# A change to a kernel

A Trainium2 kernel in Tile. Each change is traced through the code before it is run; then its result is given, and at the end why.

## The inputs

From the reference program:

~~~python
D_MODEL = 1024
BATCH = 1
SEQ = 256
DEPTH = 1
GRID_W = 64
CTX_LEN = 256
MLA_HEADS = 8
MLA_Q_RANK = 256
MLA_KV_RANK = 256
MLA_NOPE = 64
MLA_ROPE = 32
MLA_V = 64
MLA_SCALE = (MLA_NOPE + MLA_ROPE) ** -0.5
Q_BLOCK = 128
RET_HEADS = 4
RET_DK = 128
RET_DV = 128
RET_CHUNK = 128
D_FF = 2816
CONV_WIDTH = 3
ROPE_BASE = 10000.0
EPS = 1e-6
MLA_WIDTH = MLA_HEADS * MLA_V
RET_WIDTH = RET_HEADS * RET_DV
MIX_WIDTH = MLA_WIDTH + RET_WIDTH
IN_SIZES = (MLA_Q_RANK, MLA_KV_RANK, MLA_ROPE, RET_HEADS * RET_DK, RET_HEADS * RET_DK, RET_WIDTH, RET_WIDTH)
IN_SPLITS = tuple(int(v) for v in np.cumsum(IN_SIZES)[:-1])
IN_COLS = int(sum(IN_SIZES))
CHUNK = 64
D_MIX = D_MODEL
SWA_HEAD_DIM = 64
SWA_HEADS = (D_MIX // 2) // SWA_HEAD_DIM
SWA_KV_HEADS = 2
SWA_WIDTH = SWA_HEADS * SWA_HEAD_DIM
SWA_KV_WIDTH = SWA_KV_HEADS * SWA_HEAD_DIM
WINDOW = 128
WINDOW_CHUNKS = WINDOW // CHUNK
HGRN_HEAD_DIM = 128
HGRN_WIDTH = D_MIX - SWA_WIDTH
D_IN = sum(IN_SIZES_2)
MEM_LEN = 256
def setup_inputs(seed=0):
    out = dict(first_inputs(seed))
    for name, value in second_inputs(seed + 1).items():
        if name != "x":
            out[name + "_2"] = value
    return out
def setup_inputs(seed=0):
    import zlib
    import numpy as np
    out = dict(_drawn_inputs(seed))
    spreads = {}
    factors = {'g_norm1': 7.161,
     'g_q': 8.0,
     'g_kv': 8.0,
     'g_ret': 8.0,
     'g_norm2': 6.408,
     'conv_b': 6.005,
     'sinks_2': 64.0,
     'hgrn_lb_2': 5.966}
    for name, (base, spread) in spreads.items():
        noise = np.random.default_rng([zlib.crc32(name.encode()), seed]).standard_normal(out[name].shape)
        drawn = base * np.exp(spread * noise) if base else spread * noise
        out[name] = __import__('jax').numpy.asarray(drawn.astype(out[name].dtype))
    for name, factor in factors.items():
        out[name] = (out[name] * factor).astype(out[name].dtype)
    return out
~~~

## The kernel

This version passes the check below. Parts that the changes do not touch are left out, as marked.

~~~python
import math
from contextlib import ExitStack
import numpy as np
import concourse.bass as bass
import concourse.tile as tile
from concourse import mybir
F32 = mybir.dt.float32
F32R = mybir.dt.float32r
BF16 = mybir.dt.bfloat16
U32 = mybir.dt.uint32
AF = mybir.ActivationFunctionType
ALU = mybir.AluOpType
AX = mybir.AxisListType
PSUM = bass.MemoryType.PSUM
P = 128
T = 256
D = 1024
KD = D // P
FF = 2816
KF = FF // P
EPS = 1e-6
LAG = 6
FM_COLS = {}
# ... lines 24 to 29 left out
NFM = _o
ROW_COLS = {}
_o = 0
for _n, _w in (("g_ret", 512), ("onorm", 128), ("sinks", 8), ("ret_decay", 8), ("g_final", 1024),
               ("g_mix_post", 1024), ("g_x_post", 1024), ("g_ffn_post", 1024), ("b_ada", 6144)):
    ROW_COLS[_n] = (_o, _o + _w)
    _o += _w
NROW = _o
CST = {}
_o = 0
for _n, _w in (("ident", 128), ("mcos", 64), ("msin", 64), ("rcos", 128), ("rsin", 256), ("wexp", 4),
               ("rpos", 384), ("rneg", 384), ("ipos", 256)):
    CST[_n] = (_o, _o + _w)
    _o += _w
NCST1 = _o
NC1 = CST["rpos"][0]
CST2 = {}
_o = 0
for _n, _w in (("causal", 128), ("swa", 256)):
    CST2[_n] = (_o, _o + _w)
    _o += _w
NCST2 = _o
def body(tc, A, out):
    nc = tc.nc
    es = ExitStack()
    with es:
        _body(nc, tc, A, out, es)
def _body(nc, tc, A, out, es):
    pool = lambda name, bufs=1, **kw: es.enter_context(tc.tile_pool(name=name, bufs=bufs, **kw))
    cp = pool("cp")
    ps = pool("ps", space=PSUM)
    sm = pool("sm", bufs=6)
    per = pool("per")
    def acc_tile():
        return ps.tile([P, 512], F32, tag="acc", name="acc", bufs=4)
    def tr_tile():
        return ps.tile([P, 512], F32, tag="tr", name="tr", bufs=2)
    def at_tile():
        return ps.tile([P, 512], F32, tag="at", name="at", bufs=2)
    def small(w=1, tag="sm", bufs=None):
        kw = {} if bufs is None else {"bufs": bufs}
        return sm.tile([P, w], F32, tag=f"{tag}{w}", name=f"{tag}{w}", **kw)
    fm = cp.tile([P, NFM], F32, name="fm")
    nc.sync.dma_start(fm, A["fm"])
    FM = lambda n, i=None: (fm[:, FM_COLS[n][0]:FM_COLS[n][1]] if i is None
                            else fm[:, FM_COLS[n][0] + i:FM_COLS[n][0] + i + 1])
    def bc_row(dst, name, a=0, b=None):
        o, e = ROW_COLS[name]
        e = e if b is None else o + b
        o = o + a
        nc.sync.dma_start(dst, A["rows"][0:1, o:e].broadcast_to([P, e - o]))
    mhalf = cp.tile([P, 8], F32, name="mhalf")
    nc.vector.memset(mhalf, -0.5)
    ones = cp.tile([P, P], F32, name="ones")
    nc.vector.memset(ones, 1.0)
    ident = cp.tile([P, P], F32, name="ident")
    nc.sync.dma_start(ident, A["cst1"][:, 0:128])
    junk = cp.tile([P, 512], BF16, name="junk")
    def finish_rstd(ss, n, w=1, mul=None):
        r = small(w, "rs")
        nc.gpsimd.tensor_scalar(out=r, in0=ss, scalar1=1.0 / n, scalar2=EPS, op0=ALU.mult, op1=ALU.add)
        nc.gpsimd.tensor_tensor(out=r, in0=r, in1=mhalf[:, 0:w], op=ALU.pow)
        return r
    def rms(parts, n):
        parts = [p[:, i:min(i + 512, p.shape[-1])] for p in parts for i in range(0, p.shape[-1], 512)]
        ss = small(len(parts), "ss")
        for i, a in enumerate(parts):
            w = a.shape[-1]
            nc.scalar.activation(junk[:, 0:w], a, AF.Square, accum_out=ss[:, i:i + 1])
        if len(parts) > 1:
            s1 = small(1, "ss")
            nc.vector.tensor_tensor(out=s1, in0=ss[:, 0:1], in1=ss[:, 1:2], op=ALU.add)
            ss = s1
        return finish_rstd(ss, n)
    def split_from(h, l, src):
        nc.scalar.copy(h, src)
        nc.vector.tensor_tensor(out=l, in0=src, in1=h.bitcast(F32), op=ALU.subtract)
    def transpose_split(src, dh, dl, nblk):
        for b in range(0, nblk, 4):
            m = min(4, nblk - b)
            t = tr_tile()
            for j in range(m):
                nc.tensor.transpose(t[:, j * P:(j + 1) * P], src[:, (b + j) * P:(b + j + 1) * P], ident)
            tv = t[:, 0:m * P].rearrange("p (j n) -> p j n", j=m)
            split_from(dh[:, b:b + m, :], dl[:, b:b + m, :], tv)
    class Xt:
        def __init__(self, pl, tag, nk, n, bufs):
            self.h = pl.tile([P, nk, n], F32R, tag=tag + "h", name=tag + "h", bufs=bufs)
            self.l = pl.tile([P, nk, n], F32R, tag=tag + "l", name=tag + "l", bufs=bufs)
        def half(self, t):
            return self.h[:, :, t * P:(t + 1) * P], self.l[:, :, t * P:(t + 1) * P]
    def mm3(accs, xh, xl, wh, wl, first, last):
        for i, a in enumerate(accs):
            nc.tensor.matmul(a, lhsT=xh, rhs=wh[i], start=first, stop=False)
        for i, a in enumerate(accs):
            nc.tensor.matmul(a, lhsT=xh, rhs=wl[i], start=False, stop=False)
        for i, a in enumerate(accs):
            nc.tensor.matmul(a, lhsT=xl, rhs=wh[i], start=False, stop=last)
    class Weights:
        def __init__(self, pl, nraw, nsplit):
            self.base, self.nraw, self.nsplit = pl, nraw, nsplit
            self.ext, self.next, self.n = None, 0, 0
        def extend(self, pl, nsplit):
            self.ext, self.next, self.n = pl, nsplit, 0
        def raw(self):
            return self.base.tile([P, 1024], F32, tag="raw", name="raw", bufs=self.nraw)
        def pair(self):
            n = self.n
            self.n += 1
            late = self.ext is not None and (n // self.next) % 2
            pl, tag, bufs = (self.ext, "x", self.next) if late else (self.base, "w", self.nsplit)
            return [pl.tile([P, 1024], F32R, tag=tag + c, name=tag + c, bufs=bufs) for c in "hl"]
        def unit(self, ap, nk, width, gains=None):
# ... lines 143 to 145 left out
            if nk == 1:
                nc.sync.dma_start(raw[:, 0:n], ap)
            else:
                nc.sync.dma_start(raw[:, 0:n].rearrange("p (k n) -> p k n", k=nk),
                                  ap.rearrange("(k p) n -> p k n", p=P))
            if gains is None:
                nc.scalar.copy(wh[:, 0:n], raw[:, 0:n])
                nc.vector.tensor_tensor(out=wl[:, 0:n], in0=raw[:, 0:n], in1=wh[:, 0:n].bitcast(F32),
                                        op=ALU.subtract)
            else:
                for k in range(nk):
                    s = slice(k * width, (k + 1) * width)
                    nc.scalar.activation(wh[:, s], raw[:, s], AF.Copy, scale=gains[k])
                    nc.vector.scalar_tensor_tensor(out=wl[:, s], in0=raw[:, s], scalar=gains[k],
                                                   in1=wh[:, s].bitcast(F32), op0=ALU.mult,
                                                   op1=ALU.subtract)
            return wh, wl
    class Unit:
        def __init__(self, W, ap, ks, width, gain=None):
            self.W, self.ap, self.ks, self.width, self.gain = W, ap, ks, width, gain
            self.t = None
        def get(self):
            if self.t is None:
                g = None if self.gain is None else [FM(self.gain, k) for k in self.ks]
                self.t = self.W().unit(self.ap, len(self.ks), self.width, g)
            return self.t
    def units_for(W, w, c0, width, K, gain=None):
        nk = max(1, min(K, 1024 // width))
        res = []
        for k in range(0, K, nk):
            res.append(Unit(W, w[k * P:(k + nk) * P, c0:c0 + width], list(range(k, k + nk)), width, gain))
        return res
    def gemm_unit(accs, xs, u, K):
        wh, wl = u.get()
        for j, k in enumerate(u.ks):
            o = j * u.width
            step = u.width if u.width <= 512 else 512
            whs = [wh[:, o + i:o + i + step] for i in range(0, u.width, step)]
            wls = [wl[:, o + i:o + i + step] for i in range(0, u.width, step)]
            mm3(accs, xs[0][:, k, :], xs[1][:, k, :], whs, wls, k == 0, k == K - 1)
    xr = [per.tile([P, D], F32, name=f"xr{t}") for t in range(2)]
    KV = lambda shape, dt=F32: per.tile(list(shape), dt, tag="kv", name="kv", bufs=4)
    kTm = [KV((P, 4, T)) for _ in range(2)]
    vm = [KV((P, D)) for _ in range(2)]
    A2 = per.tile([P, 8], F32, name="A2")
    B2 = per.tile([P, 8], F32, name="B2")
    XT = lambda: Xt(per, "xT", 8, T, 2)
    bct = lambda: per.tile([P, D], F32, tag="bc", name="bc", bufs=2)
    WP = Weights(pool("wp"), 4, 4)
    W = lambda: WP
    silc = cp.tile([P, 8, 2], F32, name="silc")
    nc.scalar.activation(silc.rearrange("p k s -> p s k"), fm[:, 0:16].rearrange("p (s k) -> p s k", s=2), AF.Silu)
    with ExitStack() as e1:
        p1 = lambda name, bufs=1: e1.enter_context(tc.tile_pool(name=name, bufs=bufs))
        s = p1("s1")
        S8 = lambda shape=(P, 8, T), dt=F32: s.tile(list(shape), dt, tag="s8", name="s8", bufs=4)
        S4 = lambda shape=(P, 1024), dt=F32: s.tile(list(shape), dt, tag="s4", name="s4", bufs=9)
        S2 = lambda shape=(P, 512), dt=F32: s.tile(list(shape), dt, tag="s2", name="s2", bufs=5)
        S1 = lambda shape=(P, 256), dt=F32: s.tile(list(shape), dt, tag="s1k", name="s1k", bufs=4)
        c1 = s.tile([P, NC1 - 128], F32, name="c1")
        C1 = lambda n: c1[:, CST[n][0] - 128:CST[n][1] - 128]
        memr = []
        for t in range(2):
            m = S4()
            nc.sync.dma_start(m, A["mem"][t * P:(t + 1) * P, :])
            memr.append(m)
        memT_h = S8(dt=F32R)
        memT_l = S8(dt=F32R)
        for t in range(2):
            r = rms([memr[t]], D)
            mn = S4()
            nc.scalar.activation(mn, memr[t], AF.Copy, scale=r)
            transpose_split(mn, memT_h[:, :, t * P:(t + 1) * P], memT_l[:, :, t * P:(t + 1) * P], 8)
        def ada_acc(g, eng=None):
            a = S4()
            nc.gpsimd.memset(a, 0.0)
            o = ROW_COLS["b_ada"][0] + g * 1024
            nc.sync.dma_start(a[0:1, :], A["rows"][0:1, o:o + 1024])
            return a
        def ada_unit(g, k, accs):
            raw = W().raw()
            nc.sync.dma_start(raw, A["w_ada"][k * P:(k + 1) * P, g * 1024:(g + 1) * 1024])
            for a, off in accs:
                nc.vector.scalar_tensor_tensor(out=a, in0=raw, scalar=silc[:, k, off:off + 1], in1=a,
                                               op0=ALU.mult, op1=ALU.add)
        def ada_fm(acc, dst):
            for b in range(0, 8, 4):
                t = tr_tile()
                for j in range(4):
                    nc.tensor.transpose(t[:, j * P:(j + 1) * P], acc[:, (b + j) * P:(b + j + 1) * P], ident)
                nc.vector.tensor_reduce(out=dst[:, b:b + 4], in_=t.rearrange("p (j n) -> p j n", j=4),
                                        axis=AX.X, op=ALU.add)
        def ada_bc(acc, dst):
            for i in range(2):
                t = tr_tile()
                nc.tensor.matmul(t, lhsT=ones, rhs=acc[:, i * 512:(i + 1) * 512], start=True, stop=True)
                nc.scalar.copy(dst[:, i * 512:(i + 1) * 512], t)
        def scale_gain(dst, sc, gname):
            nc.vector.scalar_tensor_tensor(out=dst, in0=sc, scalar=1.0, in1=FM(gname), op0=ALU.add, op1=ALU.mult)
        acc0 = [ada_acc(0), ada_acc(0)]
        mem_steps = []
        for g in range(2):
            st = {}
            def k_step(u, i, g=g, st=st):
                if i == 0:
                    st["acc"] = [acc_tile(), acc_tile()]
                wh, wl = u.get()
                for j, k in enumerate(u.ks):
                    for wt, xt, fl in ((wh, memT_h, 0), (wh, memT_l, 1), (wl, memT_h, 2)):
                        for b in range(4):
                            nc.tensor.matmul(st["acc"][b // 2][:, (b % 2) * T:(b % 2 + 1) * T],
                                             lhsT=wt[:, j * 512 + b * P:j * 512 + (b + 1) * P],
                                             rhs=xt[:, k, :], start=k == 0 and fl == 0 and b % 2 == 0,
                                             stop=k == 7 and fl == 2, skip_group_check=True)
                if i == 3:
                    for b in range(2):
                        nc.scalar.copy(kTm[g][:, b * 2:b * 2 + 2, :],
                                       st["acc"][b].rearrange("p (j n) -> p j n", j=2))
            for i, u in enumerate(units_for(W, A["wk_x"], g * 512, 512, 8, "g_mem")):
                mem_steps.append(lambda u=u, i=i, f=k_step: f(u, i))
        for g in range(2):
            st = {}
            def v_step(u, i, g=g, st=st):
                if i == 0:
                    st["acc"] = [acc_tile(), acc_tile()]
                for t in range(2):
                    sl = slice(t * P, (t + 1) * P)
                    gemm_unit([st["acc"][t]], (memT_h[:, :, sl], memT_l[:, :, sl]), u, 8)
                    if i == 3:
                        nc.scalar.copy(vm[t][:, g * 512:(g + 1) * 512], st["acc"][t])
            for i, u in enumerate(units_for(W, A["wv_x"], g * 512, 512, 8, "g_mem")):
                mem_steps.append(lambda u=u, i=i, f=v_step: f(u, i))
        xnT = S8()
        cnT = S8()
        def norm_T(src, dst, t):
            r = rms([src], D)
            n = S4()
            nc.scalar.activation(n, src, AF.Copy, scale=r)
            for b in range(0, 8, 4):
                tt = tr_tile()
                for j in range(4):
                    nc.tensor.transpose(tt[:, j * P:(j + 1) * P], n[:, (b + j) * P:(b + j + 1) * P], ident)
                nc.scalar.copy(dst[:, b:b + 4, t * P:(t + 1) * P], tt.rearrange("p (j n) -> p j n", j=4))
        sc_ps = [at_tile() for _ in range(2)]
        def ada_pe(k):
            raw = W().raw()
            nc.sync.dma_start(raw, A["w_ada"][k * P:(k + 1) * P, 1024:2048])
            for i in range(2):
                nc.tensor.matmul(sc_ps[i][0:2, :], lhsT=silc[:, k, :], rhs=raw[:, i * 512:(i + 1) * 512],
                                 start=k == 0, stop=k == 7)
        n_mem = 0
        for i in range(16):
            if i == 3:
                for t in range(2):
                    nc.sync.dma_start(xr[t], A["x"][t * P:(t + 1) * P, :])
            if i == 6:
                ctxr = []
                for t in range(2):
                    m = S4()
                    nc.sync.dma_start(m, A["ctx"][t * P:(t + 1) * P, :])
                    ctxr.append(m)
            if i == 8:
                nc.sync.dma_start(c1, A["cst1"][:, 128:NC1])
            if i % 2 == 1:
                ada_unit(0, i // 2, [(acc0[0], 0), (acc0[1], 1)])
            else:
                ada_pe(i // 2)
            if i % 3 != 2 and n_mem < 10:
                mem_steps[n_mem]()
                n_mem += 1
            if i == 6:
                for t in range(2):
                    norm_T(xr[t], xnT, t)
            if i == 9:
                for t in range(2):
                    norm_T(ctxr[t], cnT, t)
        scr = S4((2, 1024))
        for i in range(2):
            nc.scalar.copy(scr[:, i * 512:(i + 1) * 512], sc_ps[i][0:2, :])
        sct = tr_tile()
        for k in range(8):
            nc.tensor.transpose(sct[:, 2 * k:2 * k + 2], scr[:, k * P:(k + 1) * P], ident[0:2, 0:2])
        sc1 = small(16, "sc1", 1)
        for i in range(2):
            nc.vector.tensor_tensor(out=sc1[:, i * 8:i * 8 + 8], in0=sct[:, 0:16].rearrange("p (k s) -> p k s", s=2)[:, :, i],
                                    in1=FM("b_sc1"), op=ALU.add)
        def mod_split(xnT, acc_sh, sc, nm):
            sh = small(8, "mod" + nm, 1)
            ada_fm(acc_sh, sh)
            scale_gain(sc, sc, "g_norm1")
            X = XT()
            for k in range(8):
                nc.vector.tensor_scalar(out=xnT[:, k, :], in0=xnT[:, k, :], scalar1=sc[:, k:k + 1],
                                        scalar2=sh[:, k:k + 1], op0=ALU.mult, op1=ALU.add)
                if k % 4 == 3:
                    q = slice(k - 3, k + 1)
                    split_from(X.h[:, q, :], X.l[:, q, :], xnT[:, q, :])
            return X
        hx = mod_split(xnT, acc0[0], sc1[:, 0:8], "x")
        mem_steps[10]()
        mem_steps[11]()
        hc = mod_split(cnT, acc0[1], sc1[:, 8:16], "c")
        rdec = cp.tile([P, 8], F32, name="rdec")
        bc_row(rdec, "ret_decay")
        lg = cp.tile([P, 8], F32, name="lg")
        nc.scalar.activation(lg, rdec, AF.Exp)
        nc.vector.tensor_scalar(out=lg, in0=lg, scalar1=-1.0, scalar2=None, op0=ALU.mult)
        wst = cp.tile([P, 2, 2, 4], F32, name="wst")
        for d in range(2):
            for jc in range(2):
                nc.vector.tensor_scalar(out=wst[:, d, jc, :], in0=lg[:, d * 4:d * 4 + 4],
                                        scalar1=C1("wexp")[:, d * 2 + jc:d * 2 + jc + 1], scalar2=None, op0=ALU.mult)
        nc.scalar.activation(wst, wst, AF.Exp)
        rqT = S4((P, 4, T))
        rkT = S4((P, 4, T))
        vx = S4((P, 2, 512))
        vc = S4((P, 2, 512))
        kcf = S4((P, 2, 512))
        kcb = S4((P, 2, 512))
        ada_queue = [(g, k) for g in (2, 4, 3) for k in range(8)]
        ada_cur = {}
        gt1 = bct()
        def ada_tick(n=1):
            for _ in range(n):
                if not ada_queue:
                    return
                g, k = ada_queue.pop(0)
                if k == 0:
                    ada_cur[g] = ada_acc(g)
                ada_unit(g, k, [(ada_cur[g], 0)])
                if k == 7:
                    a = ada_cur[g]
                    if g == 2:
                        ada_bc(a, gt1)
                    elif g == 3:
                        ada_fm(a, B2)
                    else:
                        ada_fm(a, A2)
                        scale_gain(A2, A2, "g_norm2")
        def proj(c0, width, toks, ticks=(1, 0)):
            us = units_for(W, A["w_in"], c0, width, 8)
            accs = [[acc_tile()] for _ in toks]
            for i, u in enumerate(us):
                for a, xs in zip(accs, toks):
                    gemm_unit([a[0][:, 0:width]], xs, u, 8)
                ada_tick(ticks[i % 2])
            return [a[0] for a in accs]
        TX = [hx.half(0), hx.half(1)]
        TC = [hc.half(0), hc.half(1)]
        def ret_rope(acc, t, dstT):
            t1 = S2()
            t2 = S2()
            av = acc.rearrange("p (h s n) -> p h s n", h=4, s=2)
            t1v = t1.rearrange("p (h s n) -> p (h s) n", h=4, s=2)
            t2v = t2.rearrange("p (h s n) -> p h s n", h=4, s=2)
            cosb = C1("rcos")[:, t * 64:(t + 1) * 64].unsqueeze(1).broadcast_to([P, 8, 64])
            nc.vector.tensor_tensor(out=t1v, in0=acc.rearrange("p (h n) -> p h n", h=8), in1=cosb, op=ALU.mult)
            for sd in range(2):
                sn = C1("rsin")[:, t * 128 + sd * 64:t * 128 + (sd + 1) * 64].unsqueeze(1).broadcast_to([P, 4, 64])
                nc.vector.tensor_tensor(out=t2v[:, :, sd, :], in0=av[:, :, 1 - sd, :], in1=sn, op=ALU.mult)
            nc.vector.tensor_tensor(out=t1, in0=t1, in1=t2, op=ALU.add)
            tt = tr_tile()
            for h in range(4):
                nc.tensor.transpose(tt[:, h * P:(h + 1) * P], t1[:, h * P:(h + 1) * P], ident)
            nc.scalar.copy(dstT[:, :, t * P:(t + 1) * P], tt.rearrange("p (h n) -> p h n", h=4))
        for i in range(12, 16):
            mem_steps[i]()
        accs = proj(544, 512, TX)
        for t in range(2):
            ret_rope(accs[t], t, rqT)
# ... lines 416 to 419 left out
        for u in us:
            wh, wl = u.get()
            k = u.ks[0]
            for t in range(2):
                xh, xl = TX[t][0][:, k, :], TX[t][1][:, k, :]
                mm3([aq[t][:, 0:256], akv[t][:, 0:288]], xh, xl, [wh[:, 0:256], wh[:, 256:544]],
                    [wl[:, 0:256], wl[:, 256:544]], k == 0, k == 7)
# ... lines 427 to 435 left out
        kpe = s.tile([P, 4, 32], F32, name="kpe")
        for t in range(2):
# ... lines 438 to 445 left out
            transpose_split(cq, cqT_h[:, :, t * P:(t + 1) * P], cqT_l[:, :, t * P:(t + 1) * P], 2)
        def rope32(dst, src, t, nh):
            cb = C1("mcos")[:, t * 32:(t + 1) * 32]
            sb = C1("msin")[:, t * 32:(t + 1) * 32]
            t1 = S1((P, nh, 32))
            t2 = S1((P, nh, 2, 2, 8))
            nc.vector.tensor_tensor(out=t1, in0=src, in1=cb.unsqueeze(1).broadcast_to([P, nh, 32]), op=ALU.mult)
            sv = src.rearrange("p h (r s e) -> p h r s e", r=2, s=2)
            sn = sb.rearrange("p (r s e) -> p r s e", r=2, s=2)
            for sd in range(2):
                nc.vector.tensor_tensor(out=t2[:, :, :, sd, :], in0=sv[:, :, :, 1 - sd, :],
                                        in1=sn[:, :, sd, :].unsqueeze(1).broadcast_to([P, nh, 2, 8]), op=ALU.mult)
            nc.vector.tensor_tensor(out=dst, in0=t1, in1=t2.rearrange("p h r s e -> p h (r s e)"), op=ALU.add)
# ... lines 459 to 520 left out
        SC = 96.0 ** -0.5
        def mla_half(t):
            o = acc_tile()
            sums = small(8, "sums")
            for h in range(8):
                sc = at_tile()
                nc.tensor.matmul(sc, lhsT=qTa[0:96, h, t * P:(t + 1) * P], rhs=kTa[h // 4][0:96, h % 4, :],
                                 start=True, stop=True)
                mx = small(1, "mx")
                nc.vector.tensor_reduce(out=mx, in_=sc, axis=AX.X, op=ALU.max)
                nc.vector.tensor_scalar(out=mx, in0=mx, scalar1=-SC, scalar2=None, op0=ALU.mult)
                pr = S2()
                nc.scalar.activation(pr, sc, AF.Exp, scale=SC, bias=mx, accum_out=sums[:, h:h + 1])
                tt = tr_tile()
                for j in range(4):
                    nc.tensor.transpose(tt[:, j * P:(j + 1) * P], pr[:, j * P:(j + 1) * P], ident)
                pT = S2()
                if h % 2:
                    nc.scalar.copy(pT, tt)
                else:
                    nc.vector.tensor_copy(pT, tt)
                for j in range(4):
# ... lines 543 to 550 left out
        mla_half(0)
        accs = proj(1056, 512, TX + TC, (2, 1))
        for t in range(2):
            ret_rope(accs[t], t, rkT)
        for t in range(2):
            for d, dst in ((0, kcf), (1, kcb)):
                nc.vector.tensor_tensor(out=dst[:, t, :].rearrange("p (h e) -> p h e", h=4),
                                        in0=accs[2 + t].rearrange("p (h e) -> p h e", h=4),
                                        in1=wst[:, d, t, :].unsqueeze(2).broadcast_to([P, 4, P]), op=ALU.mult)
        accs = proj(1568, 512, TX + TC, (2, 1))
        for t in range(2):
            nc.scalar.copy(vx[:, t, :], accs[t])
        for t in range(2):
            nc.scalar.copy(vc[:, t, :], accs[2 + t])
        mla_half(1)
        KS = 128.0 ** -0.5
        yn = S4((P, 2, 512))
        cr = S4()
        nc.sync.dma_start(cr, A["cst1"][:, NC1:NCST1])
        ipos = cr[:, 768:1024]
        ineg = S1()
        nc.vector.tensor_scalar(out=ineg, in0=ipos, scalar1=-1.0, scalar2=float(T + 1), op0=ALU.mult, op1=ALU.add)
        for h in range(4):
            hs = slice(h * P, (h + 1) * P)
            st = at_tile()
            for d, kc_ in ((0, kcf), (1, kcb)):
                for jc in range(2):
                    nc.tensor.matmul(st[:, d * P:(d + 1) * P], lhsT=kc_[:, jc, hs], rhs=vc[:, jc, hs],
                                     start=jc == 0, stop=jc == 1)
            sts = S1()
            nc.scalar.copy(sts, st[:, 0:256])
            qf = S1()
            qb = S1()
            nc.scalar.activation(qf, ipos, AF.Exp, scale=lg[:, h:h + 1])
            nc.scalar.activation(qb, ineg, AF.Exp, scale=lg[:, 4 + h:5 + h])
            nc.vector.tensor_tensor(out=qf, in0=qf, in1=rqT[:, h, :], op=ALU.mult)
            nc.vector.tensor_tensor(out=qb, in0=qb, in1=rqT[:, h, :], op=ALU.mult)
            ds_ = S2((P, 384))
            nc.vector.tensor_scalar(out=ds_, in0=cr[:, 384:768], scalar1=lg[:, 4 + h:5 + h], scalar2=None, op0=ALU.mult)
            nc.vector.scalar_tensor_tensor(out=ds_, in0=cr[:, 0:384], scalar=lg[:, h:h + 1], in1=ds_,
                                           op0=ALU.mult, op1=ALU.add)
            nc.scalar.activation(ds_, ds_, AF.Exp)
            at = at_tile()
            for jc in range(2):
                nc.tensor.matmul(at[:, jc * T:(jc + 1) * T], lhsT=rkT[:, h, jc * P:(jc + 1) * P], rhs=rqT[:, h, :],
                                 start=True, stop=True)
            aw = S2((P, 2, T))
            for jc in range(2):
                o = 128 - 128 * jc
                nc.vector.tensor_tensor(out=aw[:, jc, :], in0=at[:, jc * T:(jc + 1) * T],
# ... lines 601 to 604 left out
            for t in range(2):
                ts_ = slice(t * P, (t + 1) * P)
                y = yp[:, ts_]
                nc.tensor.matmul(y, lhsT=aw[:, 0, ts_], rhs=vx[:, 0, hs], start=True, stop=False)
                nc.tensor.matmul(y, lhsT=aw[:, 1, ts_], rhs=vx[:, 1, hs], start=False, stop=False)
                nc.tensor.matmul(y, lhsT=qf[:, ts_], rhs=sts[:, 0:P], start=False, stop=False)
                nc.tensor.matmul(y, lhsT=qb[:, ts_], rhs=sts[:, P:2 * P], start=False, stop=True)
            for t in range(2):
                nc.vector.bn_stats(out=bn[:, t * 6:t * 6 + 6], in_=yp[:, t * P:(t + 1) * P])
                nc.vector.bn_aggr(out=mv[:, t * 2:t * 2 + 2], in_=bn[:, t * 6:t * 6 + 6])
            rs = small(2, "grs", 2)
            nc.gpsimd.tensor_scalar(out=rs, in0=mv.rearrange("p (h s) -> p h s", s=2)[:, :, 1], scalar1=KS * KS,
                                    scalar2=EPS, op0=ALU.mult, op1=ALU.add)
            nc.gpsimd.tensor_tensor(out=rs, in0=rs, in1=mhalf[:, 0:2], op=ALU.pow)
            nc.gpsimd.tensor_scalar(out=rs, in0=rs, scalar1=KS, scalar2=None, op0=ALU.mult)
            for t in range(2):
                nc.vector.tensor_scalar(out=yn[:, t, hs], in0=yp[:, t * P:(t + 1) * P], scalar1=mv[:, 2 * t:2 * t + 1],
                                        scalar2=rs[:, t:t + 1], op0=ALU.subtract, op1=ALU.mult)
        gret = S2()
        bc_row(gret, "g_ret")
        accs = proj(2080, 512, TX, (0, 0))
        for t in range(2):
            gate = S2()
            nc.scalar.activation(gate, accs[t], AF.Silu)
            nc.vector.tensor_tensor(out=gate, in0=gate, in1=gret, op=ALU.mult)
            nc.vector.tensor_tensor(out=yn[:, t, :], in0=yn[:, t, :], in1=gate, op=ALU.mult)
            transpose_split(yn[:, t, :], oX.h[:, 4:8, t * P:(t + 1) * P], oX.l[:, 4:8, t * P:(t + 1) * P], 4)
        ada_tick(100)
    WP.extend(pool("wx"), 4)
    s2 = pool("s2")
    G4 = lambda shape=(P, 1024), dt=F32: s2.tile(list(shape), dt, tag="g4", name="g4", bufs=11)
    S2 = lambda shape=(P, 512), dt=F32: s2.tile(list(shape), dt, tag="t2", name="t2", bufs=3)
    c2 = s2.tile([P, NCST2], F32, name="c2")
    nc.sync.dma_start(c2, A["cst2"])
    C2 = lambda n: c2[:, CST2[n][0]:CST2[n][1]]
    shared = {}
    def once(name, f):
        if name not in shared:
            shared[name] = f()
        return shared[name]
    def drive(gens, lag):
        g0, g1 = gens
        n = 0
        live0 = live1 = True
        while live0 or live1:
            if live0:
                live0 = next(g0, "end") != "end"
            n += 1
            if live1 and (n > lag or not live0):
                live1 = next(g1, "end") != "end"
    def gemm(units, xs, K, nacc, width=512):
        accs = [acc_tile() for _ in range(nacc)]
        for u in units:
            gemm_unit([a[:, 0:width] for a in accs], xs, u, K)
            yield
        return accs
# ... lines 661 to 663 left out
    def seg1(t):
        accs = yield from gemm(wout_units, oX.half(t), 8, 2)
        for i in range(2):
            c = slice(i * 512, (i + 1) * 512)
            tmp = S2()
            nc.vector.tensor_tensor(out=tmp, in0=accs[i], in1=gt1[:, c], op=ALU.mult)
            nc.vector.tensor_tensor(out=xr[t][:, c], in0=xr[t][:, c], in1=tmp, op=ALU.add)
        r = rms([xr[t]], D)
        xn = G4()
        nc.scalar.activation(xn, xr[t], AF.Copy, scale=r)
        for b in range(0, 8, 4):
            tt = tr_tile()
            for j in range(4):
                nc.tensor.transpose(tt[:, j * P:(j + 1) * P], xn[:, (b + j) * P:(b + j + 1) * P], ident)
            hf = S2()
            for j in range(4):
                nc.vector.tensor_scalar(out=hf[:, j * P:(j + 1) * P], in0=tt[:, j * P:(j + 1) * P],
                                        scalar1=A2[:, b + j:b + j + 1], scalar2=B2[:, b + j:b + j + 1],
                                        op0=ALU.mult, op1=ALU.add)
            sl = (slice(None), slice(b, b + 4), slice(t * P, (t + 1) * P))
            split_from(h2.h[sl], h2.l[sl], hf.rearrange("p (j n) -> p j n", j=4))
        yield
        for part in range(2):
            a, = yield from gemm(up0_units[part], h2.half(t), 8, 1)
            u0 = once(f"u0{part}", lambda: G4((P, 2, 512)))
            nc.scalar.copy(u0[:, t, :], a)
    drive([seg1(0), seg1(1)], LAG)
    gt2 = bct()
    def conv_block(acc, f, dst):
        nc.scalar.activation(dst, acc, AF.Identity, scale=FM("conv1", f), bias=FM("conv_b", f))
        nc.vector.scalar_tensor_tensor(out=dst[:, 1:T], in0=acc[:, 0:T - 1], scalar=FM("conv0", f),
                                       in1=dst[:, 1:T], op0=ALU.mult, op1=ALU.add)
        nc.vector.scalar_tensor_tensor(out=dst[:, 0:T - 1], in0=acc[:, 1:T], scalar=FM("conv2", f),
                                       in1=dst[:, 0:T - 1], op0=ALU.mult, op1=ALU.add)
    def ffn_up(g):
        width = 512 if g < 5 else 256
        nb = width // P
        ya = G4((P, 4, T))
        yg = G4((P, 4, T))
        for part, dst in ((0, ya), (1, yg)):
            accs = [(tr_tile if part == 0 else at_tile)() for _ in range(nb // 2)]
            if g == 0:
                for b in range(nb):
                    for t in range(2):
                        nc.tensor.transpose(accs[b // 2][:, (b % 2) * T + t * P:(b % 2) * T + (t + 1) * P],
                                            shared[f"u0{part}"][:, t, b * P:(b + 1) * P], ident)
            for u in units_for(W, A["w_up"], part * FF + g * 512, width, 8) if g else ():
                wh, wl = u.get()
                for j, k in enumerate(u.ks):
                    for wt, xt, fl in ((wh, h2.h, 0), (wh, h2.l, 1), (wl, h2.h, 2)):
                        for b in range(nb):
                            nc.tensor.matmul(accs[b // 2][:, (b % 2) * T:(b % 2 + 1) * T],
                                             lhsT=wt[:, j * width + b * P:j * width + (b + 1) * P],
                                             rhs=xt[:, k, :], start=k == 0 and fl == 0 and b % 2 == 0,
                                             stop=k == 7 and fl == 2, skip_group_check=True)
            for b in range(nb):
                conv_block(accs[b // 2][:, (b % 2) * T:(b % 2 + 1) * T], part * KF + g * 4 + b, dst[:, b, :])
        nc.scalar.activation(yg[:, 0:nb, :], yg[:, 0:nb, :], AF.Silu)
        nc.vector.tensor_tensor(out=ya[:, 0:nb, :], in0=ya[:, 0:nb, :], in1=yg[:, 0:nb, :], op=ALU.mult)
        hh = G4((P, 4, T), F32R)
        hl = G4((P, 4, T), F32R)
        split_from(hh[:, 0:nb, :], hl[:, 0:nb, :], ya[:, 0:nb, :])
        return hh, hl
    def ffn_down(u, t, hT, accs):
        k = u.ks[0]
        hh, hl = hT[k // 4]
        sl = slice(t * P, (t + 1) * P)
        wh, wl = u.get()
        mm3(accs, hh[:, k % 4, sl], hl[:, k % 4, sl], [wh[:, 0:512], wh[:, 512:1024]],
            [wl[:, 0:512], wl[:, 512:1024]], k == 0, k == KF - 1)
    acc5 = [None]
    def ada5(k):
        if k == 0:
            acc5[0] = G4()
            nc.gpsimd.memset(acc5[0], 0.0)
            o = ROW_COLS["b_ada"][0] + 5 * 1024
            nc.sync.dma_start(acc5[0][0:1, :], A["rows"][0:1, o:o + 1024])
        raw = W().raw()
        nc.sync.dma_start(raw, A["w_ada"][k * P:(k + 1) * P, 5 * 1024:6 * 1024])
        nc.vector.scalar_tensor_tensor(out=acc5[0], in0=raw, scalar=silc[:, k, 0:1], in1=acc5[0],
                                       op0=ALU.mult, op1=ALU.add)
        if k == 7:
            for i in range(2):
                t = tr_tile()
                nc.tensor.matmul(t, lhsT=ones, rhs=acc5[0][:, i * 512:(i + 1) * 512], start=True, stop=True)
                nc.scalar.copy(gt2[:, i * 512:(i + 1) * 512], t)
    wdown_units = units_for(W, A["w_down"], 0, 1024, KF)
    hT1 = []
    dacc = [[acc_tile(), acc_tile()] for _ in range(2)]
    for g in range(6):
        hT1.append(ffn_up(g))
        if 1 <= g < 5:
            for u in wdown_units[4 * g - 4:4 * g]:
                for t in range(2):
                    ffn_down(u, t, hT1, dacc[t])
            if g < 3:
                for k in range(4 * g - 4, 4 * g):
                    ada5(k)
    ones_w2 = {
        "w_in": [units_for(W, A["w_in_2"], c0, w, 8, "g_mix_pre")
                 for c0, w in ((0, 512), (512, 256), (768, 512), (1280, 512), (1792, 512), (2304, 512))],
        "w_out": units_for(W, A["w_out_2"], 0, 1024, 8),
        "wq": units_for(W, A["wq_x"], 0, 1024, 8, "g_x_pre"),
        "wo": units_for(W, A["wo_x"], 0, 1024, 8),
        "gate": [units_for(W, A["w_gate"], g * 512, 512 if g < 5 else 256, 8, "g_ffn_pre") for g in range(6)],
        "up": [units_for(W, A["w_up2"], g * 512, 512 if g < 5 else 256, 8, "g_ffn_pre") for g in range(6)],
        "down": units_for(W, A["w_down2"], 0, 1024, KF),
    }
    bcs = {}
    def bc_once(name):
        if name not in bcs:
            bcs[name] = bct()
            bc_row(bcs[name], name)
        return bcs[name]
    onb = s2.tile([P, P], F32, name="onb")
    bc_row(onb, "onorm")
    snk = s2.tile([P, 8], F32, name="snk")
    bc_row(snk, "sinks")
    lbd = cp.tile([P, 8], F32, name="lbd")
    l0, l1 = FM("lb0"), FM("lb1")
    lmx = cp.tile([P, 4], F32, name="lmx")
    nc.vector.tensor_tensor(out=lmx, in0=l0, in1=l1, op=ALU.max)
    nc.vector.tensor_tensor(out=lbd[:, 0:4], in0=l0, in1=lmx, op=ALU.subtract)
    nc.vector.tensor_tensor(out=lbd[:, 4:8], in0=l1, in1=lmx, op=ALU.subtract)
    nc.scalar.activation(lbd, lbd, AF.Exp)
    nc.vector.tensor_tensor(out=lmx, in0=lbd[:, 0:4], in1=lbd[:, 4:8], op=ALU.add)
    nc.vector.reciprocal(lmx, lmx)
    lb = cp.tile([P, 4], F32, name="lb")
    lbm = cp.tile([P, 4], F32, name="lbm")
    nc.vector.tensor_tensor(out=lb, in0=lbd[:, 0:4], in1=lmx, op=ALU.mult)
    nc.vector.tensor_scalar(out=lbm, in0=lb, scalar1=-1.0, scalar2=1.0, op0=ALU.mult, op1=ALU.add)
    ATs = s2.tile([P, 512], F32, name="ATs")
    nc.gpsimd.memset(ATs, 0.0)
    def pair():
        g4 = G4()
        return g4[:, 0:512], g4[:, 512:1024]
    def post_norm(t, accs, gname):
        r = rms(accs, D)
        g = bc_once(gname)
        for i in range(2):
            c = slice(i * 512, (i + 1) * 512)
            tmp = S2()
            nc.vector.scalar_tensor_tensor(out=tmp, in0=accs[i], scalar=r, in1=g[:, c], op0=ALU.mult, op1=ALU.mult)
            nc.vector.tensor_tensor(out=xr[t][:, c], in0=xr[t][:, c], in1=tmp, op=ALU.add)
    def state():
        a, b = G4(), G4()
        return ([a[:, 0:512], a[:, 512:1024], b[:, 0:512]], b[:, 512:768],
                b[:, 768:1024].rearrange("p (c n) -> p c n", c=2))
# ... lines 812 to 841 left out
        nc.scalar.activation(ks, d1, AF.Exp, scale=-1.0)
# ... lines 843 to 855 left out
        at = at_tile()
# ... lines 857 to 903 left out
    def hgrn3(t, yh, gh):
        ts_ = slice(t * P, (t + 1) * P)
        nc.vector.tensor_tensor(out=yh, in0=yh, in1=gh, op=ALU.mult)
        yX = once("yX", XT)
        transpose_split(yh, yX.h[:, 4:8, ts_], yX.l[:, 4:8, ts_], 4)
# ... lines 909 to 1018 left out
        accs = dacc[t]
# ... lines 1020 to 1059 left out
        accs = yield from gemm(ones_w2["w_out"], shared["yX"].half(t), 8, 2)
# ... lines 1061 to 1065 left out
        accs = yield from gemm(ones_w2["wq"], u2.half(t), 8, 2)
        yield from xattn(t, accs, r)
        accs = yield from gemm(ones_w2["wo"], shared["oxX"].half(t), 8, 2)
# ... lines 1069 to 1088 left out
        accs = [acc_tile() for _ in range(2)]
# ... lines 1090 to 1099 left out
    def ang(p, dim):
        inv = (f(10000.0) ** (-np.arange(0, dim, 2, dtype=f) / f(dim))).astype(f)
        return (p.astype(f)[:, None] * inv[None, :]).astype(f)
# ... lines 1103 to 1135 left out
    rows = {"g_ret": g("g_ret"), "onorm": g("hgrn_onorm_2"), "sinks": g("sinks_2"),
            "ret_decay": g("ret_decay"), "g_final": g("g_final"), "g_mix_post": g("g_mix_post_2"),
            "g_x_post": g("g_x_post_2"), "g_ffn_post": g("g_ffn_post_2"), "b_ada": g("b_ada")}
# ... lines 1139 to 1153 left out
def kernel(**inputs):
# ... lines 1155 to 1159 left out
    for name, a in _layout(inputs).items():
        arrays[f"in_{name}_dram"] = a
        aps[name] = nc.dram_tensor(f"in_{name}_dram", a.shape, mybir.dt.from_np(a.dtype), kind="ExternalInput").ap()
    out = nc.dram_tensor("out_0_dram", (T, D), F32, kind="ExternalOutput").ap()
# ... lines 1164 to 1168 left out
~~~

## The check

Each version is built for the chip and then run in the instruction-level simulator with its race detector on. The run must end, and the outputs must be finite and agree with the reference within bounds. A version can fail by a data race, a semaphore race, a deadlock, NaN or inf, wrong values, a read of memory that it has not written, or a refusal by the build. The simulator fills memory that was never written with NaN and refuses most reads of bytes that still belong to an earlier tile. Tile gives a tile its slot at its first write; tiles of one tag take their slots in the order in which the code first writes them, while other ready work may be reordered; a deadlock over slots is found when the kernel is built.

## Change 1, to the kernel above

~~~diff
--- before.py
+++ after.py
@@ -58,7 +58,7 @@
     pool = lambda name, bufs=1, **kw: es.enter_context(tc.tile_pool(name=name, bufs=bufs, **kw))
     cp = pool("cp")
     ps = pool("ps", space=PSUM)
-    sm = pool("sm", bufs=6)
+    sm = pool("sm", bufs=3)
     per = pool("per")
     def acc_tile():
         return ps.tile([P, 512], F32, tag="acc", name="acc", bufs=4)
@@ -191,7 +191,7 @@
     B2 = per.tile([P, 8], F32, name="B2")
     XT = lambda: Xt(per, "xT", 8, T, 2)
     bct = lambda: per.tile([P, D], F32, tag="bc", name="bc", bufs=2)
-    WP = Weights(pool("wp"), 4, 4)
+    WP = Weights(pool("wp"), 5, 4)
     W = lambda: WP
     silc = cp.tile([P, 8, 2], F32, name="silc")
     nc.scalar.activation(silc.rearrange("p k s -> p s k"), fm[:, 0:16].rearrange("p (s k) -> p s k", s=2), AF.Silu)
@@ -201,7 +201,7 @@
         S8 = lambda shape=(P, 8, T), dt=F32: s.tile(list(shape), dt, tag="s8", name="s8", bufs=4)
         S4 = lambda shape=(P, 1024), dt=F32: s.tile(list(shape), dt, tag="s4", name="s4", bufs=9)
         S2 = lambda shape=(P, 512), dt=F32: s.tile(list(shape), dt, tag="s2", name="s2", bufs=5)
-        S1 = lambda shape=(P, 256), dt=F32: s.tile(list(shape), dt, tag="s1k", name="s1k", bufs=4)
+        S1 = lambda shape=(P, 256), dt=F32: s.tile(list(shape), dt, tag="s1k", name="s1k", bufs=3)
         c1 = s.tile([P, NC1 - 128], F32, name="c1")
         C1 = lambda n: c1[:, CST[n][0] - 128:CST[n][1] - 128]
         memr = []
@@ -232,9 +232,9 @@
             for b in range(0, 8, 4):
                 t = tr_tile()
                 for j in range(4):
-                    nc.tensor.transpose(t[:, j * P:(j + 1) * P], acc[:, (b + j) * P:(b + j + 1) * P], ident)
-                nc.vector.tensor_reduce(out=dst[:, b:b + 4], in_=t.rearrange("p (j n) -> p j n", j=4),
-                                        axis=AX.X, op=ALU.add)
+                    nc.tensor.matmul(t[:, j:j + 1], lhsT=acc[:, (b + j) * P:(b + j + 1) * P], rhs=ones[:, 0:1],
+                                     start=True, stop=True)
+                nc.vector.tensor_copy(dst[:, b:b + 4], t[:, 0:4])
         def ada_bc(acc, dst):
             for i in range(2):
                 t = tr_tile()
@@ -335,8 +335,12 @@
             scale_gain(sc, sc, "g_norm1")
             X = XT()
             for k in range(8):
-                nc.vector.tensor_scalar(out=xnT[:, k, :], in0=xnT[:, k, :], scalar1=sc[:, k:k + 1],
-                                        scalar2=sh[:, k:k + 1], op0=ALU.mult, op1=ALU.add)
+                if k % 2:
+                    nc.scalar.activation(xnT[:, k, :], xnT[:, k, :], AF.Identity, scale=sc[:, k:k + 1],
+                                         bias=sh[:, k:k + 1])
+                else:
+                    nc.vector.tensor_scalar(out=xnT[:, k, :], in0=xnT[:, k, :], scalar1=sc[:, k:k + 1],
+                                            scalar2=sh[:, k:k + 1], op0=ALU.mult, op1=ALU.add)
                 if k % 4 == 3:
                     q = slice(k - 3, k + 1)
                     split_from(X.h[:, q, :], X.l[:, q, :], xnT[:, q, :])
@@ -362,9 +366,10 @@
         vc = S4((P, 2, 512))
         kcf = S4((P, 2, 512))
         kcb = S4((P, 2, 512))
-        ada_queue = [(g, k) for g in (2, 4, 3) for k in range(8)]
+        ada_queue = [(g, k) for g in (2, 4, 3, 5) for k in range(8)]
         ada_cur = {}
         gt1 = bct()
+        gt2 = bct()
         def ada_tick(n=1):
             for _ in range(n):
                 if not ada_queue:
@@ -377,6 +382,8 @@
                     a = ada_cur[g]
                     if g == 2:
                         ada_bc(a, gt1)
+                    elif g == 5:
+                        ada_bc(a, gt2)
                     elif g == 3:
                         ada_fm(a, B2)
                     else:
@@ -622,7 +629,7 @@
                                         scalar2=rs[:, t:t + 1], op0=ALU.subtract, op1=ALU.mult)
         gret = S2()
         bc_row(gret, "g_ret")
-        accs = proj(2080, 512, TX, (0, 0))
+        accs = proj(2080, 512, TX, (2, 2))
         for t in range(2):
             gate = S2()
             nc.scalar.activation(gate, accs[t], AF.Silu)
@@ -688,7 +695,6 @@
             u0 = once(f"u0{part}", lambda: G4((P, 2, 512)))
             nc.scalar.copy(u0[:, t, :], a)
     drive([seg1(0), seg1(1)], LAG)
-    gt2 = bct()
     def conv_block(acc, f, dst):
         nc.scalar.activation(dst, acc, AF.Identity, scale=FM("conv1", f), bias=FM("conv_b", f))
         nc.vector.scalar_tensor_tensor(out=dst[:, 1:T], in0=acc[:, 0:T - 1], scalar=FM("conv0", f),
@@ -731,22 +737,6 @@
         wh, wl = u.get()
         mm3(accs, hh[:, k % 4, sl], hl[:, k % 4, sl], [wh[:, 0:512], wh[:, 512:1024]],
             [wl[:, 0:512], wl[:, 512:1024]], k == 0, k == KF - 1)
-    acc5 = [None]
-    def ada5(k):
-        if k == 0:
-            acc5[0] = G4()
-            nc.gpsimd.memset(acc5[0], 0.0)
-            o = ROW_COLS["b_ada"][0] + 5 * 1024
-            nc.sync.dma_start(acc5[0][0:1, :], A["rows"][0:1, o:o + 1024])
-        raw = W().raw()
-        nc.sync.dma_start(raw, A["w_ada"][k * P:(k + 1) * P, 5 * 1024:6 * 1024])
-        nc.vector.scalar_tensor_tensor(out=acc5[0], in0=raw, scalar=silc[:, k, 0:1], in1=acc5[0],
-                                       op0=ALU.mult, op1=ALU.add)
-        if k == 7:
-            for i in range(2):
-                t = tr_tile()
-                nc.tensor.matmul(t, lhsT=ones, rhs=acc5[0][:, i * 512:(i + 1) * 512], start=True, stop=True)
-                nc.scalar.copy(gt2[:, i * 512:(i + 1) * 512], t)
     wdown_units = units_for(W, A["w_down"], 0, 1024, KF)
     hT1 = []
     dacc = [[acc_tile(), acc_tile()] for _ in range(2)]
@@ -756,9 +746,6 @@
             for u in wdown_units[4 * g - 4:4 * g]:
                 for t in range(2):
                     ffn_down(u, t, hT1, dacc[t])
-            if g < 3:
-                for k in range(4 * g - 4, 4 * g):
-                    ada5(k)
     ones_w2 = {
         "w_in": [units_for(W, A["w_in_2"], c0, w, 8, "g_mix_pre")
                  for c0, w in ((0, 512), (512, 256), (768, 512), (1280, 512), (1792, 512), (2304, 512))],
~~~

### Trace

1. The hunks in order.
 - `sm` default bufs 6 to 3: tags `rs1`, `ss1`, `ss2`, `sums8`, `mx1` and other `small` tags without their own bufs.
 - `Weights(..., 4, 4)` to `(5, 4)`: tag `raw` has 5 slots of 4096 bytes per partition.
 - `s1k` bufs 4 to 3: 1024 bytes each.
 - `ada_fm`: four transposes and a reduce become four one-column matmuls against `ones[:, 0:1]`, then a copy of `t[:, 0:4]`.
 - `mod_split`: odd k goes to ScalarE Identity with scale and bias pointers.
 - `ada_queue` gains g = 5; `gt2 = bct()` moves up beside `gt1`; `ada_tick` handles g == 5.
 - Gate projection ticks (0, 0) to (2, 2).
 - The old `gt2` and the `ada5` block go, with their `G4` tile and PE work.

2. Space. `raw` grows by 4096 bytes. `s1k` shrinks by 1024. For `sm`, each default tag loses 3 slots of a few bytes, up to whatever padding applies. The wp pool lives for the whole kernel, so the growth is there in both phases. The second phase keeps `g4` at 11 and `t2` at 3, so it gains 4096 bytes less the `sm` saving. Total capacity use cannot be formed, because `_constants`, FM widths and parts of the tags are left out.
 A partial sum for phase one: `kv` 4×4096 = 16384; `xr` 8192; `xT` h and l 2×2×8192 = 32768; `bc` 8192; wp: 5×4096 + 8×4096 = 53248; s8 4×8192 = 32768; s4 9×4096 = 36864; s2 5×2048 = 10240; s1k 3072. These come to 201728 bytes. `c1` adds (64+64+128+256+4)×4 = 2064, `kpe` 512, `ones` and `ident` 1024, `junk` 1024, giving 206352. The Trainium skill's SBUF page puts usable space near 208 KiB, 212992 bytes, so about 6640 remain for `fm`, `sm`, the small `cp` tiles and the left-out tiles of phase one.
 `fm` holds at least 16 + gains + conv (4×44 = 176) + several 8s, roughly 260 floats, about 1.1 KiB. The small tags at 3 slots cost little if unpadded. The few others (`sc1`, `modx`, `modc`, `grs`) and the small `cp` tiles may add about 1.5 KiB. The sum stays near the limit but under it on what is printed; the drop in `sm` and `s1k` looks sized to pay for the extra `raw` slot. Unprinted tiles leave this open.
 Phase two: 16384 + 8192 + 32768 + 8192 + 53248, `wx` 8×4096 = 32768, g4 45056, t2 6144 is 202752; c2 1536, ATs 2048, onb 512, snk 32, ones, ident and junk 2048 is 208928. About 4064 bytes are left for `fm`, `sm` and the small tiles. `fm` about 1.1 KiB and `sm` at the lower end of about 1.5 to 3 KiB fit narrowly. Before the change `raw` cost 4096 less. Unprinted tiles in the second phase decide this, so the figure is not closed.

3. Are three `sm` slots enough, or can a deadlock arise? In the printed uses, `rms` writes `ss2`, then `ss1`, then `rs1`; the result `r` is read soon after. In the memory norm, `r` is consumed before the next. In `mla_half`, `sums8` is one per call, and `mx1` is consumed by the Exp of its head. In seg2, `r` passes to `xattn(t, accs, r)` across yields: two generators, each holding perhaps one or two `rs1` tiles. With a lag of 6 the two tokens interleave, so up to two held `r` values and one transient: three. A generator holding two at once while the other holds two would need four. Printed `post_norm` consumes its `r` immediately. The `r` before wq is held into `xattn`; if `post_norm` comes after, that `r` is dead. A stall here needs an older tile whose last reader follows the newer tile's write in code order; with three slots, the others still held, the fourth later write must precede that reader. Lines 1061 to 1065 and seg2 are left out; the printed lines do not show four.

4. Does `s1k` at 3 hold? `ineg` is written first in the retention part and read in every head's `qb` Exp, through h = 3. Each head allocates `sts`, `qf`, `qb`, all S1. First writes in code order: `ineg` slot 0, `sts`(0) slot 1, `qf`(0) slot 2, then `qb`(0) is the fourth tile. Its slot would need a release. `ineg` is read by `qb`(0)'s own writing Exp, and by three later heads, so `ineg` cannot be released before. `sts`(0) is read by the `yp` matmuls with `sts[:, 0:P]`, and again alongside `lhsT=qb[:, ts_]`. `qf`(0) is read by `lhsT=qf[:, ts_], rhs=sts[:, 0:P]`.

5. Could `qf`(0) be freed without `qb`(0)? Its matmul for t = 0 follows two `aw` matmuls and precedes the `qb` matmul of t = 0. For t = 1, the `qf` matmul sits after t = 0's `qb` matmul on the one PE queue. The release of `qf`(0) depends on all its accessors, so on that t = 1 matmul, which follows t = 0's `qb` matmul in program order. Even if the scheduler moved ready work, the matmuls for t = 0 and t = 1 write the same `yp` tile, tracked by bank, so t = 1's `qf` matmul stays behind t = 0's `qb` matmul. That one reads `qb`(0), which needs the slot. `sts`(0) is released only after `rhs=sts[:, P:2 * P]` with `qb`. All three occupants wait for work that needs the fourth tile: a circular wait.

6. Is S1 the first-phase lambda here? It is: the retention loop lies inside the `with ExitStack() as e1` block, and only `S2` is rebound later. Lines 601 to 604, left out, lie after the `qb` write and cannot free `ineg`, which head 3 still reads. With four slots the passing code fits exactly: `ineg` plus three per head, the next head reusing `sts`, `qf`, `qb`. The count agrees with the old constant of 4.

7. Remaining places. In `ada_fm`, out is [128, 1], K = 128 partitions of `acc`, and the sum over p of `acc[p, m]` matches the old transpose and reduce. Each column has `start=True`; later starts clear bits, not data, per the Trainium skill's PSUM page, and no column accumulates. The copy reads exactly columns 0 to 3, all written.

8. `mod_split`: `scale=sc`, `bias=sh` are [128, 1] SBUF operands, legal on ScalarE; in-place Identity computes the same affine.

9. `gt2`: tag `bc` has two slots, `gt1` and `gt2`; `gt2` is written by `ada_bc` at g == 5, k == 7, and `bc_once` tiles come later, as before. `ada_tick(100)` drains whatever the gate ticks leave. The fourth `ada_acc` takes an `s4` slot; at most nine live: `rqT, rkT, vx, vc, kcf, kcb, yn, cr` plus one accumulator, with the earlier eight partly dead by the gate projection. That does not block on the printed lines.

10. Weighing. The space sums are tight and not closed by printed lines; a refusal there is possible. The slot cycle in tag `s1k` is certain: four tiles live together in head 0 with three slots. The forecast is a deadlock, found while the kernel is built.

Verdict before the run: it deadlocks (chance of passing: 4 in 100).

### Result

The version deadlocked.

~~~text
DeadlockException: Deadlock detected!
Tile raw_2383 (needed by I-2384, InstDMACopy from kernel.py::227) is waiting for a slot of tag 'raw' (without tag= or offset=, a tile's tag is its name) of pool 'wp' (bufs=5); all of that tag's slots are held by raw_2332, raw_2335, raw_2356, raw_2359, raw_2380.
Tile s1k_2103 (needed by I-2105, InstActivation from kernel.py::592) is waiting for a slot of tag 's1k' (without tag= or offset=, a tile's tag is its name) of pool 's1' (bufs=3); all of that tag's slots are held by s1k_2093, s1k_2100, s1k_2102.
Tile at_2200 (needed by I-2201, InstMatmult from kernel.py::602) is waiting for a slot of tag 'at' (without tag= or offset=, a tile's tag is its name) of pool 'ps' (bufs=2); all of that tag's slots are held by at_2139, at_2183.
If the tiles on a line above must be live at the same time, raise bufs= for their tag or give some of them another tag.
  line 1151, in kernel: with _tile.TileContext(nc) as tc:
~~~

## Trying a fix

Steps 4 and 5 found this fault: `s1k_2093`, `s1k_2100` and `s1k_2102` fit `ineg`, `sts` and `qf`, and `s1k_2103` fits `qb`, wanted by the Exp, with bufs=3. Deriving `qb` straight from `ipos` removes the tile that spans all heads and keeps the smaller pool.

~~~diff
--- before.py
+++ after.py
@@ -355,4 +355,6 @@
         nc.scalar.activation(lg, rdec, AF.Exp)
         nc.vector.tensor_scalar(out=lg, in0=lg, scalar1=-1.0, scalar2=None, op0=ALU.mult)
+        nc.vector.tensor_scalar(out=rdec[:, 0:4], in0=lg[:, 4:8], scalar1=-1.0, scalar2=None, op0=ALU.mult)
+        nc.vector.tensor_scalar(out=rdec[:, 4:8], in0=lg[:, 4:8], scalar1=float(T + 1), scalar2=None, op0=ALU.mult)
         wst = cp.tile([P, 2, 2, 4], F32, name="wst")
         for d in range(2):
@@ -576,6 +578,4 @@
         nc.sync.dma_start(cr, A["cst1"][:, NC1:NCST1])
         ipos = cr[:, 768:1024]
-        ineg = S1()
-        nc.vector.tensor_scalar(out=ineg, in0=ipos, scalar1=-1.0, scalar2=float(T + 1), op0=ALU.mult, op1=ALU.add)
         for h in range(4):
             hs = slice(h * P, (h + 1) * P)
@@ -590,5 +590,5 @@
             qb = S1()
             nc.scalar.activation(qf, ipos, AF.Exp, scale=lg[:, h:h + 1])
-            nc.scalar.activation(qb, ineg, AF.Exp, scale=lg[:, 4 + h:5 + h])
+            nc.scalar.activation(qb, ipos, AF.Exp, scale=rdec[:, h:h + 1], bias=rdec[:, 4 + h:5 + h])
             nc.vector.tensor_tensor(out=qf, in0=qf, in1=rqT[:, h, :], op=ALU.mult)
             nc.vector.tensor_tensor(out=qb, in0=qb, in1=rqT[:, h, :], op=ALU.mult)
~~~

Each head now needs three `s1k` tiles, `sts`, `qf` and `qb`, all released before the next head needs them. The exponent is unchanged in algebra, since scale is -lg and bias is 257 times lg; its rounding shifts slightly. `rdec` is dead after the first Exp, so no space is added. The waits for `raw` and `at` are likely consequences, but a separate `raw` cycle, the tight space total or a hidden small-tile wait could still show. Chance of passing: 76 in 100.

The patched version passed the check.

The run confirms that the `s1k` wait is gone with bufs=3 kept; the patched version was not run on a chip. The patch cures the fault and gives up only the old rounding of the `qb` exponent. The forecast's "all released before the next head needs them" is too strong: the next head's first writes can wait for that release. The waits for `raw` and `at` needed no mending.

## Why change 1 failed

The rule is Tile's: a tile takes its slot at its first write and keeps it until its accessors are done, so a tile written before a loop and read in every trip takes a slot away from each trip. Here the code gives tag `s1k` its slot count. Before the change `bufs=4` left exactly one slot for `qb`.

The waits on `raw` and `at` were consequences, since the patch touches neither tag and passes.

On a chip. The build stops while the instructions are being ordered, so no program exists and nothing reaches a chip.

The trace in hindsight. The forecast of a deadlock was right. Step 4 decided it by counting the live tiles, step 5 closed the circle and step 6 explained why four slots sufficed. Step 3 miscounts: it says "the fourth later write must precede that reader", but with three slots, the other two still held, it is the third later write that needs the first tile's slot. The byte sums in step 2 recount correctly. Steps 2 and 3 left doubts resting on lines left out (space, and `rs1` held into `xattn`). The patched version keeps those sizes and `bufs=3` on `sm` and passes, which settles both for the check. It also passes with the new `ada_fm`, `mod_split` and `gt2` code of steps 7 to 9 in place.

To carry over. When a change lowers `bufs` for a tag, count the tiles of that tag that are live together in the tightest loop, including one written before the loop and read in every trip, and check whether any holder can be released before the next first write.
